# A change to a kernel

A Trainium2 kernel in raw Bass. Each change is traced through the code before it is run; then its result is given, and at the end why.

## The inputs

From the reference program:

~~~python
D_MODEL = 1024
BATCH = 1
SEQ = 512
DEPTH = 2
CHUNK = 64
SUB = 8
EPS = 1e-6
D_FF = 4 * D_MODEL
HALF_MIX = D_MODEL // 2
HG_DK = 128
HG_HEADS = HALF_MIX // 128
HG_DV = HALF_MIX // HG_HEADS
HG_KD = HG_HEADS * HG_DK
HG_VD = HG_HEADS * HG_DV
GLA_HEADS = HALF_MIX // 128
GLA_DV = HALF_MIX // GLA_HEADS
GLA_DK = GLA_DV // 2
GLA_KD = GLA_HEADS * GLA_DK
GLA_VD = GLA_HEADS * GLA_DV
GLA_GATE_RANK = 16
GLA_GATE_TEMP = 16.0
EVEN_SPLITS = (HG_KD, HG_KD, HG_VD, HG_VD, GLA_KD, GLA_KD, GLA_VD, GLA_VD, GLA_GATE_RANK)
EVEN_IN = 2 * HG_KD + 2 * HG_VD + 2 * GLA_KD + 2 * GLA_VD + GLA_GATE_RANK
EVEN_MIX = HG_VD + GLA_VD
MLA_HEADS = D_MODEL // 128
MLA_Q_RANK = 3 * D_MODEL // 8
MLA_KV_RANK = D_MODEL // 4
MLA_NOPE = 128
MLA_ROPE = 64
MLA_V = 128
ODD_SPLITS = (MLA_Q_RANK, MLA_KV_RANK, MLA_ROPE)
ODD_IN = MLA_Q_RANK + MLA_KV_RANK + MLA_ROPE
ROPE_THETA = 10000.0
Q_BLOCK = 128
MAX_POS_OFFSET = 8192
N_EVEN = (DEPTH + 1) // 2
N_ODD = DEPTH // 2
def setup_inputs(seed: int = 0) -> dict:
    key = jax.random.key(seed)
    ks = jax.random.split(key, 18)
    f32 = jnp.float32
    def dense(k, shape):
        return jax.random.normal(k, shape, f32) * shape[-2] ** -0.5
    def gain(k, shape):
        return 1.0 + 0.02 * jax.random.normal(k, shape, f32)
    x = jax.random.normal(ks[0], (BATCH, SEQ, D_MODEL), f32)
    offset = jax.random.randint(ks[1], (BATCH, 1), 0, MAX_POS_OFFSET, dtype=jnp.int32)
    positions = offset + jnp.arange(SEQ, dtype=jnp.int32)[None, :]
    return {
        'x': x,
        'positions': positions,
        'norm_gains': gain(ks[2], (DEPTH, 4, D_MODEL)),
        'ev_w_in': dense(ks[3], (N_EVEN, D_MODEL, EVEN_IN)),
        'hg_lb_table': 0.5 * jax.random.normal(ks[4], (N_EVEN + 1, HG_KD), f32),
        'gla_w_gate': dense(ks[5], (N_EVEN, GLA_GATE_RANK, GLA_KD)),
        'gla_b_gate': 0.1 * jax.random.normal(ks[6], (N_EVEN, GLA_KD), f32),
        'hg_out_norm': gain(ks[7], (N_EVEN, HG_DV)),
        'gla_out_norm': gain(ks[8], (N_EVEN, GLA_DV)),
        'ev_w_out': dense(ks[9], (N_EVEN, EVEN_MIX, D_MODEL)),
        'od_w_in': dense(ks[10], (N_ODD, D_MODEL, ODD_IN)),
        'mla_q_norm': gain(ks[11], (N_ODD, MLA_Q_RANK)),
        'mla_w_uq': dense(ks[12], (N_ODD, MLA_Q_RANK, MLA_HEADS * (MLA_NOPE + MLA_ROPE))),
        'mla_kv_norm': gain(ks[13], (N_ODD, MLA_KV_RANK)),
        'mla_w_ukv': dense(ks[14], (N_ODD, MLA_KV_RANK, MLA_HEADS * (MLA_NOPE + MLA_V))),
        'od_w_out': dense(ks[15], (N_ODD, MLA_HEADS * MLA_V, D_MODEL)),
        'mlp_w1': dense(ks[16], (DEPTH, D_MODEL, D_FF)),
        'mlp_w2': dense(ks[17], (DEPTH, D_FF, D_MODEL)),
    }
def setup_inputs(seed=0):
    import zlib
    import numpy as np
    out = dict(_drawn_inputs(seed))
    spreads = {}
    factors = {'hg_out_norm': 5.228, 'gla_out_norm': 5.345, 'mla_q_norm': 8.0, 'mla_kv_norm': 4.675}
    for name, (base, spread) in spreads.items():
        noise = np.random.default_rng([zlib.crc32(name.encode()), seed]).standard_normal(out[name].shape)
        drawn = base * np.exp(spread * noise) if base else spread * noise
        out[name] = __import__('jax').numpy.asarray(drawn.astype(out[name].dtype))
    for name, factor in factors.items():
        out[name] = (out[name] * factor).astype(out[name].dtype)
    return out
~~~

## The kernel

This version passes the check below. Parts that the changes do not touch are left out, as marked.

~~~python
from contextlib import ExitStack
import concourse.bass as bass
from concourse import mybir
ALU = mybir.AluOpType
ACT = mybir.ActivationFunctionType
F32 = mybir.dt.float32
F32R = mybir.dt.float32r
I32 = mybir.dt.int32
AX_X = mybir.AxisListType.X
P = 128
T = 512
D = 1024
KD = D // P
NT = T // P
# ... lines 15 to 28 left out
V_LB, V_BG, V_HGN, V_GLN, V_QN, V_KVN, V_ROWS = 64, 72, 74, 75, 76, 79, 81
STAGE, SPLIT = 2, 4
# ... lines 31 to 33 left out
PI_IN = 3.1415925
def trunk(nc, x, positions, norm_gains, ev_w_in, hg_lb_table, gla_w_gate, gla_b_gate, hg_out_norm,
# ... lines 36 to 39 left out
    PACK_OF = [0, 0, 1, 1, 2, 3, 4, 5]
    FIRST = [0, 2, 4, 5, 6, 7]
    def gate_col(o):
        return GR + (HEAD[o] - 4) * P if HEAD[o] >= 4 else HG + HEAD[o] * P
    def key_tiles(p):
        kind, a = PACKS[p]
        if kind == "gla":
            return [(("k", p), GK + a * P), (("q", p), GQ + a * P), (("z", p), None)]
        return [(("f", p), HF + a * P), (("q", p), HQ + a * P)]
    def value_tiles(p):
        kind, a = PACKS[p]
        return [(("v", o), (GV + (HEAD[o] - 4) * P) if kind == "gla" else HI + a * P)
                for o in range(8) if PACK_OF[o] == p]
# ... lines 53 to 72 stand in the diff
    tile_of_unit = []
    tile_no = {}
    unit_no = {}
    def add_tile(name, unit=None):
        tile_no[name] = len(tile_no)
        if unit is not None:
            tile_of_unit[unit] = tile_no[name]
    def add_unit(name, loads):
        unit_no[name] = len(units)
        units.append(loads)
        tile_of_unit.append(None)
        return unit_no[name]
# ... lines 85 to 88 left out
    for tile, col, *_ in SLOTS:
        if tile is not None:
            add_tile(tile, None if col is None else add_unit(tile, [((KD, P), 0, P, rows(w, col, col + P))]))
# ... lines 92 to 107 left out
    for what, c0 in (("mv", NOPE), ("mk", 0)):
# ... lines 109 to 140 left out
    with ExitStack() as ctx:
        def sb(name, shape, dt=F32, scope=ctx):
            return scope.enter_context(nc.sbuf_tensor(name, shape, dt))
        def sem(name):
            return ctx.enter_context(nc.semaphore(name))
        xT = sb("xT", [P, KD, T])
        h_hi = sb("h_hi", [P, KD, T], F32R)
        h_lo = sb("h_lo", [P, KD, T], F32R)
# ... lines 149 to 154 left out
        ident = sb("ident", [P, P])
# ... lines 156 to 158 left out
        vec = sb("vec", [P, V_ROWS])
# ... lines 160 to 162 left out
        sq = sb("sq", [P, 2, T])
        tmp = sb("tmp", [P, 2, T])
        rinv = sb("rinv", [P, 2, T])
# ... lines 166 to 168 left out
        with ExitStack() as s2:
            vbuf = sb("vbuf", [P, 4, T], F32, s2)
# ... lines 171 to 179 left out
            ke_t = sb("ke_t", [P, NT - 1, P], F32, s2)
# ... lines 181 to 203 left out
        bank = [ctx.enter_context(nc.psum_tensor(f"bank{b}", [P, T], F32)) for b in range(2)]
        pp = [ctx.enter_context(nc.psum_tensor(f"pp{b}", [P, LEVELS + 1, P], F32)) for b in range(2)]
        po = ctx.enter_context(nc.psum_tensor("po", [P, T], F32))
        misc = ctx.enter_context(nc.psum_tensor("misc", [P, T], F32))
        s_bank = [pp[0][:, 0:4, :], pp[0][:, 4:8, :], pp[1][:, 0:4, :]]
        s_bank = [v.rearrange("p a b -> p (a b)") for v in s_bank]
        t_bank = [pp[1][:, 4:8, :], misc[:, :].rearrange("p (a b) -> p a b", a=4)]
        x_in = [sem(f"x_in{i}") for i in range(4)]
        vec_in, consts_ready, vec_done = sem("vec_in"), sem("consts_ready"), sem("vec_done")
        vec_ready, pos_in, out_stored = sem("vec_ready"), sem("pos_in"), sem("out_stored")
        stage_in = [sem(f"stage_in{s}") for s in range(STAGE)]
        hi_ready, lo_ready = sem("hi_ready"), sem("lo_ready")
        tile_done = sem("tile_done")
        act_chain, dve_chain, pool_chain = sem("act_chain"), sem("dve_chain"), sem("pool_chain")
        x_ready = sem("x_ready")
        y_ready = {j: sem(f"y_ready{j}") for j in (1, 3, 5, 7)}
        sq_ready = [sem(f"sq_ready{j}") for j in range(9)]
        sq_used = [sem(f"sq_used{j}") for j in range(9)]
        r_ready = [sem(f"r_ready{j}") for j in range(9)]
        h_f32, h_high, h_ready = sem("h_f32"), sem("h_high"), sem("h_ready")
        f_sig, f_gate, f_log, b_ready = sem("f_sig"), sem("f_gate"), sem("f_log"), sem("b_ready")
        g_sig, gate_ready, q_ready, k_ready = sem("g_sig"), sem("gate_ready"), sem("q_ready"), sem("k_ready")
        v_ready, ga_ready, d_ready, e_ready = sem("v_ready"), sem("ga_ready"), sem("d_ready"), sem("e_ready")
        xl_ready, ket_done, ket_ready = sem("xl_ready"), sem("ket_done"), sem("ket_ready")
        kv_done, state_ready, p_done, p_read = sem("kv_done"), sem("state_ready"), sem("p_done"), sem("p_read")
        a_ready, o_done, o_sq, o_sum = sem("a_ready"), sem("o_done"), sem("o_sq"), sem("o_sum")
        o_rinv, o_read, mix_f32, mix_high, mix_ready = (sem("o_rinv"), sem("o_read"), sem("mix_f32"),
                                                        sem("mix_high"), sem("mix_ready"))
        c_ready, rope_ready, vt_ready, kt_ready = sem("c_ready"), sem("rope_ready"), sem("vt_ready"), sem("kt_ready")
        sin_arg, sin_ready, qn_ready, qr_ready = sem("sin_arg"), sem("sin_ready"), sem("qn_ready"), sem("qr_ready")
        s_done, nmax_ready, prob_exp, prob_ready = sem("s_done"), sem("nmax_ready"), sem("prob_exp"), sem("prob_ready")
        pt_done, pt_ready, pv_done, att_high, att_ready = (sem("pt_done"), sem("pt_ready"), sem("pv_done"),
                                                           sem("att_high"), sem("att_ready"))
        relu_ready = [sem(f"relu_ready{l}") for l in range(2)]
        hid_f32 = [sem(f"hid_f32_{l}") for l in range(2)]
        hid_high = [sem(f"hid_high{l}") for l in range(2)]
# ... lines 240 to 245 stand in the diff
        def says(name, s, value):
            read[tile_no[name]] = (s, value)
        for k in range(KD):
            says(("x", k), x_ready, k + 1)
            says(("eo", k), y_ready[1], k + 1)
            says(("oo", k), y_ready[5], k + 1)
# ... lines 252 to 256 left out
            if k < 7:
                says(("oi", k), c_ready if k < 5 else kr_read, k + 1 if k < 5 else k - 4)
            says(("mv", k // 4, k % 4), vt_ready, k + 1)
            says(("mk", k // 4, k % 4), kt_ready, k + 1)
            says(("qn", k // 2, k % 2), qn_ready, k + 1)
            says(("qr", k // 2, k % 2), rot_read, k + 1)
# ... lines 263 to 269 stand in the diff
            eng.wait_ge(*read[n])
        def wait_bank(eng, n, i=None):
            if i is None:
                if n >= 2:
                    wait_read(eng, n - 2)
            else:
                s, value = read[n - 2]
                eng.wait_ge(s, value + KD * (i - 1))
        def wait_tile(eng, n, i=0):
            eng.wait_ge(tile_done, n + 1 + 16 * i)
        def split_high(act, u, i=0):
# ... lines 281 to 283 left out
            if u >= SPLIT:
                act.wait_ge(tile_done, tile_of_unit[u - SPLIT] + 1 + 16 * i)
            n = unit_size(u)
            nc.scalar.copy(w_hi[:, u % SPLIT, 0:n], stage[:, u % STAGE, 0:n]).then_inc(hi_ready, 1)
        def split_low(dve, u, i=0):
# ... lines 289 to 292 left out
            nc.vector.tensor_tensor(w_lo[:, u % SPLIT, 0:n], stage[:, u % STAGE, 0:n],
                                    w_hi[:, u % SPLIT, 0:n].bitcast(F32), ALU.subtract).then_inc(lo_ready, 1)
        AHEAD_HI, AHEAD_LO = SPLIT, SPLIT - 1
        class Chain:
            def __init__(self, eng, s):
                self.eng, self.sem, self.n = eng, s, 0
            def link(self, ins, i=0, per=0):
                self.n += 1
                ins.then_inc(self.sem, 1)
                self.eng.wait_ge(self.sem, self.n + per * i)
# ... lines 303 to 309 left out
        def _(sp):
# ... lines 311 to 313 left out
            def stage_free(u, i=0):
                if u >= STAGE:
                    sp.wait_ge(hi_ready, u - STAGE + 1 + 16 * i)
                    sp.wait_ge(lo_ready, u - STAGE + 1 + 16 * i)
            def load(u):
                stage_free(u)
                for shape, c0, c1, src in units[u]:
                    size = shape[0] * shape[1]
                    slot = stage[:, u % STAGE, 0:size].rearrange("p (k c) -> p k c", k=shape[0])
# ... lines 323 to 354 left out
        def _(pool):
            nc.gpsimd.memset(ones[:, :], 1.0).then_inc(consts_ready, 1)
            nc.gpsimd.memset(eps[:, :], EPS).then_inc(consts_ready, 1)
            ch = Chain(pool, pool_chain)
# ... lines 359 to 396 left out
        def _(act):
            ch = Chain(act, act_chain)
# ... lines 399 to 408 left out
            def inv_rms(src, width, slot, ready):
                ch.link(nc.scalar.activation(rinv[:, slot, :], src, ACT.Ln, bias=eps[:, 0:1], scale=1.0 / width))
                nc.scalar.activation(rinv[:, slot, :], rinv[:, slot, :], ACT.Exp, scale=-0.5).then_inc(ready, 1)
            def pre_norm(j, xs, hs):
                for k in range(KD):
# ... lines 414 to 416 left out
                    nc.scalar.activation(sq[:, k % 2, :], xT[:, k, :], ACT.Square).then_inc(sq_ready[j], 1)
                act.wait_ge(sq_used[j], KD)
                inv_rms(misc[:, :], D, 0, r_ready[j])
                for k in range(KD):
                    act.wait_ge(h_f32, hs + k + 1)
                    nc.scalar.copy(h_hi[:, k, :], tmp[:, k % 2, :]).then_inc(h_high, 1)
            def y_square(j, ys, m):
# ... lines 424 to 426 left out
                nc.scalar.activation(sq[:, m % 2, :], y[:, m, :], ACT.Square).then_inc(sq_ready[j], 1)
# ... lines 428 to 440 left out
            nc.scalar.copy(ga_t[:, :], bank[n % 2][0:GATE_RANK, :]).then_inc(ga_ready, 1)
            pump(unit_no[("ga", 0)])
            def decay(p, lv):
# ... lines 444 to 452 left out
                elif lv == LEVELS:
                    nc.scalar.activation(d, d, ACT.Exp, scale=-s).then_inc(e_ready, 1)
                    if p >= 2:
                        act.wait_ge(state_ready, p - 1)
# ... lines 457 to 461 left out
            def evacuate(what, i):
                n = tile_no[(what, i)]
                ps = bank[n % 2][:, :]
                wait_tile(act, n)
                if what in ("q", "k") and i >= 3:
                    act.wait_ge(p_done, NT * FIRST[i - 2])
                if what == "f":
                    act.wait_ge(b_ready, i)
                    nc.scalar.activation(t_f[:, :], ps, ACT.Sigmoid).then_inc(f_sig, 1)
                elif what == "g":
# ... lines 472 to 474 left out
                    nc.scalar.activation(t_g[:, :], ps, ACT.Sigmoid).then_inc(g_sig, 1)
                elif what == "q":
                    scale = 1.0 if PACKS[i][0] == "hg" else GLA_DK ** -0.5
                    nc.scalar.activation(qs[i % 3], ps, ACT.Copy, scale=scale).then_inc(q_ready, 1)
                    if PACKS[i][0] == "hg":
                        act.wait_ge(f_gate, i + 1)
                        nc.scalar.activation(t_f[:, :], t_f[:, :], ACT.Ln).then_inc(f_log, 1)
                elif what == "k":
                    nc.scalar.activation(ks[i % 3], ps, ACT.Copy).then_inc(k_ready, 1)
# ... lines 484 to 489 stand in the diff
                        act.wait_ge(b_ready, i)
                    bg = vec[:, V_BG + i:V_BG + i + 1]
                    nc.scalar.activation(t_f[:, :], ps, ACT.Identity, bias=bg).then_inc(z_read, 1)
                    act.wait_ge(z_read, i + 1)
                    ch.link(nc.scalar.activation(t_g[:, :], t_f[:, :], ACT.Abs))
                    ch.link(nc.scalar.activation(t_g[:, :], t_g[:, :], ACT.Exp, scale=-1.0))
# ... lines 496 to 528 stand in the diff
                        y_square(j, 0, m - 1)
                    wait_tile(act, tile_no[(name, m)])
                    pump(unit_no[(name, m)])
                y_square(j, 0, KD - 1)
                post_norm(j)
            linear_out("eo", 1)
            pre_norm(2, KD, KD)
            def mlp(layer, j):
                n0, u0 = tile_no[("mlp", layer, 0, 0)], unit_no[("mlp", layer, 0, 0)]
                def group(i, last):
                    for m in range(2 * KD):
                        n = n0 + m
                        wait_tile(act, n, i)
                        if m < KD:
                            if m >= 2:
                                act.wait_ge(hid_f32[layer], m - 1 + KD * i)
                            nc.scalar.activation(sq[:, m % 2, :], bank[n % 2][:, :], ACT.Relu).then_inc(relu_ready[layer], 1)
                        if not last or m < 2 * KD - AHEAD_HI or layer == 0:
                            pump(u0 + m, i)
                        if m < KD:
                            act.wait_ge(hid_f32[layer], m + 1 + KD * i)
                            nc.scalar.copy(a_hi[:, m, :], tmp[:, m % 2, :]).then_inc(hid_high[layer], 1)
                        elif last and m > KD:
                            y_square(j, (GROUPS - 1) * KD, m - KD - 1)
                with act.Fori(0, GROUPS - 1) as i:
                    group(i, False)
                group(GROUPS - 1, True)
# ... lines 556 to 559 left out
            for m in range(5):
                n = tile_no[("oi", m)]
                wait_tile(act, n)
                nc.scalar.activation(y[:, m, :], bank[n % 2][:, :], ACT.Copy).then_inc(c_ready, 1)
# ... lines 564 to 566 left out
                nc.scalar.activation(sq[:, m % 2, :], y[:, m, :], ACT.Square).then_inc(sq_ready[8], 1)
# ... lines 568 to 574 left out
            for j, k in enumerate((3, 4, 0, 1, 2)):
                act.wait_ge(h_f32, 3 * KD + j + 1)
                nc.scalar.copy(h_hi[:, k, :], tmp[:, j % 2, :]).then_inc(h_high, 1)
# ... lines 578 to 580 left out
            for what in ("mv", "mk"):
                for g in range(2):
                    for j in range(4):
# ... lines 584 to 586 left out
                        nc.scalar.activation(dst, bank[n % 2][:, :], ACT.Copy).then_inc(
# ... lines 588 to 600 left out
            def att_out(h):
                act.wait_ge(pv_done, h + 1)
                nc.scalar.copy(a_hi[:, h, :], po[:, :]).then_inc(att_high, 1)
# ... lines 604 to 619 left out
        def _(dve):
            ch = Chain(dve, dve_chain)
            def pump(u, i=0):
                split_low(dve, u + AHEAD_LO, i)
            def pre_norm(j, layer, which, hs):
                dve.wait_ge(r_ready[j], 1)
                for k in range(KD + 1):
                    if 2 <= k < KD:
                        dve.wait_ge(h_ready, hs + k - 1)
                    if k < KD:
                        nc.vector.scalar_tensor_tensor(out=tmp[:, k % 2, :], in0=xT[:, k, :], scalar=gain(layer, which, k),
                                                       in1=rinv[:, 0, :], op0=ALU.mult, op1=ALU.mult).then_inc(h_f32, 1)
                    if k >= 1:
                        dve.wait_ge(h_high, hs + k)
                        nc.vector.tensor_tensor(h_lo[:, k - 1, :], tmp[:, (k - 1) % 2, :],
                                                h_hi[:, k - 1, :].bitcast(F32), ALU.subtract).then_inc(h_ready, 1)
# ... lines 636 to 643 left out
            nc.vector.tensor_copy(vec[:, :], misc[:, 0:V_ROWS]).then_inc(vec_ready, 1)
# ... lines 645 to 654 left out
            for k in range(KD):
                n = tile_no[("x", k)]
                wait_tile(dve, n)
                nc.vector.tensor_copy(xT[:, k, :], bank[n % 2][:, :]).then_inc(x_ready, 1)
# ... lines 659 to 663 left out
            def decayed(p, lv):
# ... lines 665 to 668 left out
                if lv < LEVELS:
                    L = 64 >> lv
                    nc.vector.tensor_tensor(halves(x_[:, lv, :], L)[:, :, 0, :], halves(k, L)[:, :, 0, :],
                                            halves(e, L)[:, :, 0, :], ALU.mult)
                    nc.vector.tensor_tensor(halves(x_[:, lv, :], L)[:, :, 1, :], halves(q, L)[:, :, 1, :],
                                            halves(e, L)[:, :, 1, :], ALU.mult).then_inc(xl_ready, 1)
                elif lv == LEVELS:
                    if p >= 1:
                        dve.wait_ge(ket_done, p)
                    nc.vector.tensor_tensor(ke[:, :], k, e, ALU.mult).then_inc(xl_ready, 1)
                else:
                    if p >= 2:
                        dve.wait_ge(o_done, FIRST[p - 1])
                    nc.vector.tensor_tensor(qes[p % 2], q, e, ALU.mult).then_inc(xl_ready, 1)
            def evacuate(what, i):
                n = tile_no[(what, i)]
                if what == "f":
                    a = PACKS[i][1]
                    dve.wait_ge(f_sig, i - 1)
                    ch.link(nc.vector.tensor_scalar(t_f[:, :], t_f[:, :], lbt[:, 5, a:a + 1], lbt[:, 4, a:a + 1],
                                                    ALU.mult, ALU.add))
                    nc.vector.tensor_scalar(ks[i % 3], t_f[:, :], -1.0, 1.0, ALU.mult, ALU.add).then_inc(f_gate, 1)
                elif what == "g":
                    dve.wait_ge(g_sig, i + 1)
                    if i >= GATE_SLOTS:
                        dve.wait_ge(mix_f32, i - GATE_SLOTS + 1)
                    nc.vector.tensor_tensor(y[:, i % GATE_SLOTS, :], bank[n % 2][:, :], t_g[:, :],
                                            ALU.mult).then_inc(gate_ready, 1)
                elif what == "z":
# ... lines 698 to 702 left out
            def cumulate(p):
                dve.wait_ge(f_log, p + 1)
                dve.wait_ge(f_gate, p + 1)
                for c in range(NT):
                    s = slice(c * P, (c + 1) * P)
                    ins = nc.vector.tensor_tensor_scan(b_sb[:, s], ones[:, :], t_f[:, s], 0.0, ALU.mult, ALU.add)
# ... lines 709 to 720 stand in the diff
                dve.wait_ge(mix_high, o + 1)
                nc.vector.tensor_tensor(a_lo[:, HEAD[o], :], sq[:, 1, :], a_hi[:, HEAD[o], :].bitcast(F32),
                                        ALU.subtract).then_inc(mix_ready, 1)
            def update_state(p):
                dve.wait_ge(kv_done, p + 1)
                kv = misc[:, 0:(NT - 1) * P].rearrange("p (c d) -> p c d", c=NT - 1)
                ch.link(nc.vector.tensor_copy(state[:, 0, :], kv[:, 0, :]))
                for cc in range(1, NT - 1):
                    ins = nc.vector.scalar_tensor_tensor(
                        out=state[:, cc, :], in0=state[:, cc - 1, :], scalar=e_last[:, p % 2, cc:cc + 1],
                        in1=kv[:, cc, :], op0=ALU.mult, op1=ALU.add)
                    if cc < NT - 2:
                        ch.link(ins)
                ins.then_inc(state_ready, 1)
# ... lines 735 to 742 stand in the diff
                nc.vector.tensor_tensor(pm, pp[idx % 2][:, :, :].rearrange("p l t -> p (l t)"),
                                        masks[:, :, :].rearrange("p l t -> p (l t)"), ALU.mult).then_inc(p_read, 1)
                dve.wait_ge(p_read, idx + 1)
                nc.vector.tensor_reduce(a_sb[:, idx % 4, :], pm.rearrange("p (l t) -> p t l", l=LEVELS + 1),
# ... lines 747 to 767 stand in the diff
                    wait_tile(dve, n)
                    nc.vector.tensor_copy(y[:, m, :], bank[n % 2][:, :]).then_inc(y_ready[j], 1)
                    pump(unit_no[(name, m)])
                    if name == "eo":
                        n = tile_no[("x2", m)]
                        wait_tile(dve, n)
                        nc.vector.tensor_copy(xT[:, m, :], bank[n % 2][:, :]).then_inc(x2_ready, 1)
            def mlp(layer, j):
                n0, u0 = tile_no[("mlp", layer, 0, 0)], unit_no[("mlp", layer, 0, 0)]
                nc.vector.memset(y[:, :, :], 0.0).then_inc(y_zero[layer], 1)
                dve.wait_ge(y_zero[layer], 1)
                def group(i, last):
                    for m in range(2 * KD):
                        n = n0 + m
                        if m < KD:
                            dve.wait_ge(relu_ready[layer], m + 1 + KD * i)
                            if m >= 2:
                                dve.wait_ge(hid_ready[layer], m - 1 + KD * i)
                            nc.vector.tensor_tensor(tmp[:, m % 2, :], sq[:, m % 2, :], bank[n % 2][:, :],
                                                    ALU.mult).then_inc(hid_f32[layer], 1)
                        else:
                            wait_tile(dve, n, i)
                            nc.vector.tensor_tensor(y[:, m - KD, :], y[:, m - KD, :], bank[n % 2][:, :],
                                                    ALU.add).then_inc(y_ready[j], 1)
                        if not last or m < 2 * KD - AHEAD_LO or layer == 0:
                            pump(u0 + m, i)
                        if m < KD:
                            dve.wait_ge(hid_high[layer], m + 1 + KD * i)
                            nc.vector.tensor_tensor(a_lo[:, m, :], tmp[:, m % 2, :], a_hi[:, m, :].bitcast(F32),
                                                    ALU.subtract).then_inc(hid_ready[layer], 1)
                with dve.Fori(0, GROUPS - 1) as i:
                    group(i, False)
                group(GROUPS - 1, True)
# ... lines 801 to 810 left out
            for dst, turn in ((sind, 0.0), (cosd, 0.25)):
# ... lines 812 to 822 left out
                ins = nc.vector.tensor_scalar(r_, r_, PI_IN, -PI_IN, ALU.min, ALU.max)
                if turn == 0.0:
                    ch.link(ins)
            ins.then_inc(sin_arg, 1)
# ... lines 827 to 829 left out
            def latents():
                order = ((3, V_KVN, 1), (4, V_KVN + 1, 1), (0, V_QN, 0), (1, V_QN + 1, 0), (2, V_QN + 2, 0))
                for j in range(6):
                    if 2 <= j < 5:
                        dve.wait_ge(h_ready, 3 * KD + j - 1)
                    if j < 5:
                        k, g, slot = order[j]
                        dve.wait_ge(r_ready[8], 1 if slot == 1 else 2)
                        nc.vector.scalar_tensor_tensor(out=tmp[:, j % 2, :], in0=y[:, k, :], scalar=vec[:, g:g + 1],
                                                       in1=rinv[:, slot, :], op0=ALU.mult, op1=ALU.mult).then_inc(h_f32, 1)
# ... lines 840 to 881 left out
            for j in range(4 * MLA_HEADS + 2):
# ... lines 883 to 889 left out
                if 1 <= j <= 4 * MLA_HEADS:
# ... lines 891 to 894 left out
                    nc.vector.tensor_scalar(prob[:, i % 3, 0:width], prob[:, i % 3, 0:width], stat[:, 2, i:i + 1], None,
                                            ALU.mult).then_inc(prob_ready, 1)
# ... lines 897 to 910 left out
            for m in range(2 * NT):
                n = tile_no[("out", m)]
                wait_tile(dve, n)
                nc.vector.tensor_copy(y[:, m, :], bank[n % 2][:, :]).then_inc(out_ready, 1)
        @block.tensor
        def _(pe):
            def mm3(dst, wh, wl, xh, xl_, first, last):
                nc.tensor.matmul(dst, wh, xl_, start=first, stop=False)
                nc.tensor.matmul(dst, wl, xh, start=False, stop=False)
                return nc.tensor.matmul(dst, wh, xh, start=False, stop=last)
            def slot(u, cols):
                n = unit_size(u)
                return (w_hi[:, u % SPLIT, 0:n].rearrange("p (k c) -> p k c", c=cols),
                        w_lo[:, u % SPLIT, 0:n].rearrange("p (k c) -> p k c", c=cols))
            def feature_tile(u, n, src_hi, src_lo, ready=None, base=0, i=None, kt=KD, k0=0, cols=P, c0=0, width=P, order=None):
                wh, wl = slot(u, cols)
                pe.wait_ge(lo_ready, u + 1 + (0 if i is None else 16 * (i - 1)))
                wait_bank(pe, n, i)
                for j, k in enumerate(order or range(kt)):
                    if ready is not None:
                        pe.wait_ge(ready, base + j + 1)
                    c = slice(c0, c0 + width)
                    ins = mm3(bank[n % 2][0:width, :], wh[:, k, c], wl[:, k, c], src_hi[:, k0 + k, :],
                              src_lo[:, k0 + k, :], j == 0, j == kt - 1)
                ins.then_inc(tile_done, 1)
            def sum_squares(j, k, total=KD, dst=misc, first=None, last=None):
                pe.wait_ge(sq_ready[j], k + 1)
                nc.tensor.matmul(dst[:, :], ones[:, :], sq[:, k % 2, :], start=(k == 0 if first is None else first),
                                 stop=(k == total - 1 if last is None else last)).then_inc(sq_used[j], 1)
# ... lines 940 to 944 left out
            nc.tensor.transpose(misc[:, 0:V_ROWS], vrows[:, :], ident[0:V_ROWS, 0:V_ROWS]).then_inc(vec_done, 1)
            for k in range(KD):
# ... lines 947 to 949 left out
                for t in range(NT):
                    ins = nc.tensor.transpose(bank[n % 2][:, t * P:(t + 1) * P], x_tok[:, t, k * P:(k + 1) * P], ident[:, :])
                ins.then_inc(tile_done, 1)
            pe.wait_ge(vec_ready, 1)
            norm_sums(0)
            n, u = tile_no[("ga", 0)], unit_no[("ga", 0)]
            feature_tile(u, n, h_hi, h_lo, h_ready, 0, cols=GATE_RANK, width=GATE_RANK)
            def project(tile, col):
                n = tile_no[tile]
                what, i = tile
                if what == "z":
                    pe.wait_ge(ga_ready, 1)
                    wait_bank(pe, n)
# ... lines 963 to 981 stand in the diff
                return slice(first, first + w_)
            def pairs(o, c):
                p, idx, r, s = PACK_OF[o], o * NT + c, head_rows(o), slice(c * P, (c + 1) * P)
                pe.wait_ge(xl_ready, (p + 1) * (LEVELS + 2))
                if idx >= 2:
                    pe.wait_ge(p_read, idx - 1)
                for lv in range(LEVELS):
                    nc.tensor.matmul(pp[idx % 2][:, lv, :], xls[p % 2][r, lv, s], xls[p % 2][r, lv, s],
                                     start=True, stop=True)
                nc.tensor.matmul(pp[idx % 2][:, LEVELS, :], ks[p % 3][r, s], qs[p % 3][r, s], start=True,
                                 stop=True).then_inc(p_done, 1)
            def outputs(o, c):
                p, idx, r, s = PACK_OF[o], o * NT + c, head_rows(o), slice(c * P, (c + 1) * P)
                if c == 0:
                    pe.wait_ge(v_ready, o + 1)
                    if o >= 1:
                        pe.wait_ge(o_read, o)
                pe.wait_ge(a_ready, idx + 1)
                ins = nc.tensor.matmul(po[:, s], vbuf[:, o % 4, s], a_sb[:, idx % 4, :], start=True, stop=(c == 0))
                if c >= 1:
                    pe.wait_ge(state_ready, p + 1)
# ... lines 1003 to 1017 stand in the diff
            def chunk_states(p):
# ... lines 1019 to 1052 stand in the diff
                                 order=HEAD if name == "eo" else None)
                    if m >= 1:
                        sum_squares(j, m - 1)
                    if name == "eo":
                        n = tile_no[("x2", m)]
                        pe.wait_ge(x_again, 16)
                        wait_bank(pe, n)
                        for t in range(NT):
                            ins = nc.tensor.transpose(bank[n % 2][:, t * P:(t + 1) * P],
                                                      x_tok[:, t, m * P:(m + 1) * P], ident[:, :])
                        ins.then_inc(tile_done, 1)
                sum_squares(j, KD - 1)
            def mlp(layer, j, hs):
                n0, u0 = tile_no[("mlp", layer, 0, 0)], unit_no[("mlp", layer, 0, 0)]
                def group(g, i=None, last=False):
                    n, u = n0 + 2 * KD * g, u0 + 2 * KD * g
                    for m in range(KD):
                        feature_tile(u + m, n + m, h_hi, h_lo, h_ready if g == 0 and m == 0 else None, hs, i)
                    for m in range(KD, 2 * KD):
                        ready = hid_ready[layer] if m == KD else None
                        feature_tile(u + m, n + m, a_hi, a_lo, ready, KD * (g if i is None else i), i)
                        if last and m > KD:
                            sum_squares(j, m - KD - 1)
                group(0)
                with pe.Fori(1, GROUPS - 1) as i:
                    group(1, i)
                group(GROUPS - 1, last=True)
                sum_squares(j, KD - 1)
            linear_out("eo", 1, mix_ready)
# ... lines 1082 to 1086 left out
            for m in range(7):
                feature_tile(unit_no[("oi", m)], tile_no[("oi", m)], h_hi, h_lo, h_ready if m == 0 else None, 2 * KD)
# ... lines 1089 to 1094 left out
            for g in range(2):
                u = unit_no[("mv", g)]
                wh, wl = slot(u, T)
                pe.wait_ge(lo_ready, u + 1)
                for t in range(NT):
# ... lines 1100 to 1102 left out
                    for k in range(KV_RANK_T):
                        pe.wait_ge(h_ready, 3 * KD + k + 1)
                        ins = mm3(bank[n % 2][:, :], h_hi[:, 3 + k, s], h_lo[:, 3 + k, s], wh[:, k, :], wl[:, k, :],
                                  k == 0, k == KV_RANK_T - 1)
                    ins.then_inc(tile_done, 1)
# ... lines 1108 to 1131 left out
            def transposes(j):
# ... lines 1133 to 1135 left out
                for kb in range(j % 4 + 1):
                    ins = nc.tensor.transpose(t_bank[j % 2][:, kb, :], prob[:, j % 3, kb * P:(kb + 1) * P], ident[:, :])
                ins.then_inc(pt_done, 1)
            def values(h):
# ... lines 1140 to 1142 left out
                for kb in range(NT):
                    ins = nc.tensor.matmul(po[:, kb * P:T], v_tok[:, kb, h * P:(h + 1) * P], p_t[:, kb, kb * P:T],
# ... lines 1145 to 1164 left out
            for m in range(2 * NT):
# ... lines 1166 to 1169 left out
                for k in range(4):
                    ins = nc.tensor.transpose(bank[n % 2][:, k * P:(k + 1) * P],
# ... lines 1172 to 1191 left out
~~~

## The check

Each version is built for the chip and then run in the instruction-level simulator with its race detector on. The run must end, and the outputs must be finite and agree with the reference within bounds. A version can fail by a data race, a semaphore race, a deadlock, NaN or inf, wrong values, a read of memory that it has not written, or a refusal by the build. The simulator fills memory that was never written with NaN and refuses most reads of bytes that still belong to an earlier tile.

## Change 1, to the kernel above

~~~diff
--- before.py
+++ after.py
@@ -53,20 +53,33 @@
     GATES = [(), (), (0, 1), (2, 3), (4,), (5,), (6, 7), ()]
     SLOTS = []
     for st in range(8):
-        todo = []
-        if st < 6:
-            todo += key_tiles(st)
-        todo += [(("g", o), gate_col(o)) for o in GATES[st]]
-        if 1 <= st < 7:
-            todo += value_tiles(st - 1)
+        values = value_tiles(st - 1) if 1 <= st < 7 else []
+        turned = [(("w", o), None) for (_, o), _ in values]
+        keys = key_tiles(st) if st < 6 else []
+        gates = [(("g", o), gate_col(o)) for o in GATES[st]]
+        todo = values + (keys or gates)[:1] + turned + (keys + gates)[1:]
         items = [(st - 1, lv) for lv in range(LEVELS + 2)] if 1 <= st < 7 else []
         groups = [(o, c) for o in range(8) if PACK_OF[o] == st - 2 for c in range(NT)] if st >= 2 else []
-        n = max(len(todo), 1)
-        todo += [(None, None)] * (n - len(todo))
+        todo = todo or [(None, None)] * NT
+        long_ = [i for i, (tile, col) in enumerate(todo) if col is not None or tile is None]
+        n = len(long_)
         for i, (tile, col) in enumerate(todo):
-            SLOTS.append((tile, col, items[i * len(items) // n:(i + 1) * len(items) // n],
-                          groups[i * len(groups) // n:(i + 1) * len(groups) // n],
-                          st if i == n - 1 and st < 6 else None))
+            a, b = (long_.index(i), long_.index(i) + 1) if i in long_ else (0, 0)
+            SLOTS.append((tile, col, items[a * len(items) // n:b * len(items) // n],
+                          groups[a * len(groups) // n:b * len(groups) // n],
+                          st if i == len(todo) - 1 and st < 6 else None))
+    SLOTS += [(None, None, [], [], None)] * 4
+    OUTPUTS, SQUARES, SUMS, MIXES = [[[] for _ in SLOTS] for _ in range(4)]
+    pending = []
+    for i, (tile, col, _, groups, _) in enumerate(SLOTS):
+        if col is not None or tile is None:
+            OUTPUTS[i] = pending
+            pending = groups
+            for o, c in OUTPUTS[i]:
+                if c == NT - 1:
+                    SQUARES[i].append(o)
+                    SUMS[min(i + 2, len(SLOTS) - 3)].append(o)
+                    MIXES[min(i + 3, len(SLOTS) - 2)].append(o)
     def rows(w, c0, c1):
         return w[:, c0:c1].rearrange("(k p) c -> p k c", p=P)
     units = []
@@ -240,6 +253,7 @@
         hid_ready = [sem(f"hid_ready{l}") for l in range(2)]
         y_zero = [sem(f"y_zero{l}") for l in range(2)]
         x_again, x2_ready = sem("x_again"), sem("x2_ready")
+        v_raw = sem("v_raw")
         z_read, kr_read, rot_read = sem("z_read"), sem("kr_read"), sem("rot_read")
         out_ready = sem("out_ready")
         read = {}
@@ -263,7 +277,7 @@
         says(("ga", 0), ga_ready, 1)
         for (what, i) in [t for t, *_ in SLOTS if t is not None]:
             says((what, i), *{"f": (f_sig, i - 1), "g": (gate_ready, i + 1), "q": (q_ready, i + 1),
-                              "k": (k_ready, i + 1), "z": (z_read, i + 1), "v": (v_ready, i + 1)}[what])
+                              "k": (k_ready, i + 1), "z": (z_read, i + 1), "v": (v_raw, i + 1), "w": (v_ready, i + 1)}[what])
         for k in range(KD):
             says(("x2", k), x2_ready, k + 1)
         def wait_read(eng, n):
@@ -484,6 +498,8 @@
                 elif what == "v":
                     if i >= 4:
                         act.wait_ge(o_done, i - 3)
+                    nc.scalar.activation(vbuf[:, i % 4, :], ps, ACT.Copy).then_inc(v_raw, 1)
+                elif what == "w":
                     nc.scalar.activation(vbuf[:, i % 4, :], ps, ACT.Copy).then_inc(v_ready, 1)
                 elif what == "z":
                     if i >= 1:
@@ -496,33 +512,38 @@
                     nc.scalar.activation(t_g[:, :], t_g[:, :], ACT.Ln, bias=1.0).then_inc(f_log, 1)
             def head_square(o):
                 act.wait_ge(o_done, o + 1)
+                if o >= 1:
+                    act.wait_ge(o_sum, o)
+                    act.wait_ge(mix_ready, o)
                 nc.scalar.activation(sq[:, 0, :], po[:, :], ACT.Square).then_inc(o_sq, 1)
+                nc.scalar.activation(sq[:, 1, :], po[:, :], ACT.Copy).then_inc(o_read, 1)
             def head_norm(o):
                 act.wait_ge(o_sum, o + 1)
+                if o >= 1:
+                    act.wait_ge(mix_f32, o)
                 inv_rms(misc[:, :], P, 0, o_rinv)
+            def head_high(o):
                 act.wait_ge(mix_f32, o + 1)
                 nc.scalar.copy(a_hi[:, HEAD[o], :], sq[:, 1, :]).then_inc(mix_high, 1)
-            def group(o, c):
-                p = PACK_OF[o]
-                if c == 0 and FIRST[p] == o:
-                    act.wait_ge(ket_done, p + 1)
-                    nc.scalar.activation(ke_t[:, :, :].rearrange("p c d -> p (c d)"), misc[:, 0:(NT - 1) * P],
-                                         ACT.Copy).then_inc(ket_ready, 1)
-                if c == 0 and o >= 1:
-                    head_square(o - 1)
-                if c == 1 and o >= 1:
-                    head_norm(o - 1)
-            for tile, col, items, groups, end in SLOTS:
+            for i, (tile, col, items, groups, end) in enumerate(SLOTS):
                 if tile is not None:
                     evacuate(*tile)
                     if col is not None:
                         pump(unit_no[tile])
                 for p, lv in items:
                     decay(p, lv)
+                for o in SUMS[i]:
+                    head_norm(o)
+                for o in MIXES[i]:
+                    head_high(o)
+                for o in SQUARES[i]:
+                    head_square(o)
                 for o, c in groups:
-                    group(o, c)
-            head_square(7)
-            head_norm(7)
+                    p = PACK_OF[o]
+                    if c == 0 and FIRST[p] == o:
+                        act.wait_ge(ket_done, p + 1)
+                        nc.scalar.activation(ke_t[:, :, :].rearrange("p c d -> p (c d)"), misc[:, 0:(NT - 1) * P],
+                                             ACT.Copy).then_inc(ket_ready, 1)
             def linear_out(name, j):
                 for m in range(KD):
                     if m >= 1:
@@ -709,12 +730,9 @@
                 ins.then_inc(b_ready, 1)
             def head_gate(o):
                 dve.wait_ge(o_rinv, o + 1)
-                if o >= 1:
-                    dve.wait_ge(mix_ready, o)
                 g = V_HGN if HEAD[o] < 4 else V_GLN
-                nc.vector.scalar_tensor_tensor(out=sq[:, 1, :], in0=po[:, :], scalar=vec[:, g:g + 1],
-                                               in1=rinv[:, 0, :], op0=ALU.mult, op1=ALU.mult).then_inc(o_read, 1)
-                dve.wait_ge(o_read, o + 1)
+                ch.link(nc.vector.scalar_tensor_tensor(out=sq[:, 1, :], in0=sq[:, 1, :], scalar=vec[:, g:g + 1],
+                                                       in1=rinv[:, 0, :], op0=ALU.mult, op1=ALU.mult))
                 dve.wait_ge(gate_ready, o + 1)
                 nc.vector.tensor_tensor(sq[:, 1, :], sq[:, 1, :], y[:, o % GATE_SLOTS, :], ALU.mult).then_inc(mix_f32, 1)
             def head_low(o):
@@ -735,8 +753,6 @@
             def group(o, c):
                 idx = o * NT + c
                 pm = tmp[:, :, :].rearrange("p a t -> p (a t)")
-                if c == 1 and o >= 1:
-                    head_gate(o - 1)
                 dve.wait_ge(p_done, idx + 1)
                 if idx >= 1:
                     dve.wait_ge(a_ready, idx)
@@ -747,21 +763,21 @@
                                         AX_X, ALU.add).then_inc(a_ready, 1)
                 if c == 1 and FIRST[PACK_OF[o]] == o:
                     update_state(PACK_OF[o])
-                if c == 1 and o >= 1:
-                    head_low(o - 1)
-            for tile, col, items, groups, end in SLOTS:
+            for i, (tile, col, items, groups, end) in enumerate(SLOTS):
                 if tile is not None:
                     evacuate(*tile)
                     if col is not None:
                         pump(unit_no[tile])
+                for o in MIXES[i]:
+                    head_gate(o)
                 for p, lv in items:
                     decayed(p, lv)
                 if end is not None:
                     cumulate(end)
+                for o in MIXES[i]:
+                    head_low(o)
                 for o, c in groups:
                     group(o, c)
-            head_gate(7)
-            head_low(7)
             def linear_out(name, j):
                 for m in range(KD):
                     n = tile_no[(name, m)]
@@ -963,19 +979,15 @@
                     nc.tensor.matmul(bank[n % 2][:, :], w_gate[:, i * P:(i + 1) * P], ga_t[:, :], start=True,
                                      stop=True).then_inc(tile_done, 1)
                     return
-                u = unit_no[tile]
-                if what != "v":
-                    feature_tile(u, n, h_hi, h_lo)
+                if what == "w":
+                    pe.wait_ge(v_raw, i + 1)
+                    wait_bank(pe, n)
+                    for t in range(NT):
+                        ins = nc.tensor.transpose(bank[n % 2][:, t * P:(t + 1) * P],
+                                                  vbuf[:, i % 4, t * P:(t + 1) * P], ident[:, :])
+                    ins.then_inc(tile_done, 1)
                     return
-                wh, wl = slot(u, P)
-                pe.wait_ge(lo_ready, u + 1)
-                wait_bank(pe, n)
-                for t in range(NT):
-                    s = slice(t * P, (t + 1) * P)
-                    for k in range(KD):
-                        ins = mm3(bank[n % 2][:, s], h_hi[:, k, s], h_lo[:, k, s], wh[:, k, :], wl[:, k, :],
-                                  k == 0, k == KD - 1)
-                ins.then_inc(tile_done, 1)
+                feature_tile(unit_no[tile], n, h_hi, h_lo)
             def head_rows(o):
                 w_ = P if HEAD[o] < 4 else GLA_DK
                 first = (o - FIRST[PACK_OF[o]]) * w_
@@ -1003,15 +1015,17 @@
                     ins = nc.tensor.matmul(po[:, s], state[r, c - 1, :], qes[p % 2][r, s], start=False, stop=True)
                 if c == NT - 1:
                     ins.then_inc(o_done, 1)
+            misc_read = []
             def head_sum(o):
                 pe.wait_ge(o_sq, o + 1)
+                pe.wait_ge(*misc_read[-1])
+                misc_read.append((o_rinv, o + 1))
                 nc.tensor.matmul(misc[:, :], ones[:, :], sq[:, 0, :], start=True, stop=True).then_inc(o_sum, 1)
             def transpose_keys(p):
                 pe.wait_ge(xl_ready, (p + 1) * (LEVELS + 2))
-                if p >= 1:
-                    pe.wait_ge(state_ready, p)
-                if FIRST[p] >= 2:
-                    pe.wait_ge(o_rinv, FIRST[p] - 1)
+                if misc_read:
+                    pe.wait_ge(*misc_read[-1])
+                misc_read.append((ket_ready, p + 1))
                 for c in range(NT - 1):
                     ins = nc.tensor.transpose(misc[:, c * P:(c + 1) * P], ke[:, c * P:(c + 1) * P], ident[:, :])
                 ins.then_inc(ket_done, 1)
@@ -1019,34 +1033,28 @@
                 heads = [o for o in range(8) if PACK_OF[o] == p]
                 pe.wait_ge(ket_ready, p + 1)
                 pe.wait_ge(v_ready, heads[-1] + 1)
-                if FIRST[p] >= 1:
-                    pe.wait_ge(o_rinv, FIRST[p])
+                pe.wait_ge(*misc_read[-1])
+                misc_read.append((state_ready, p + 1))
                 for c in range(NT - 1):
                     s = slice(c * P, (c + 1) * P)
                     for o in heads:
                         r = head_rows(o)
                         ins = nc.tensor.matmul(misc[r, s], ke_t[:, c, r], vbuf[:, o % 4, s], start=True, stop=True)
                 ins.then_inc(kv_done, 1)
-            def group(o, c):
-                first = FIRST[PACK_OF[o]] == o
-                if c == 1 and o >= 1:
-                    head_sum(o - 1)
-                if c == 0 and first:
-                    transpose_keys(PACK_OF[o])
-                pairs(o, c)
-                if c == 1 and first:
-                    chunk_states(PACK_OF[o])
-                if c >= 1:
-                    outputs(o, c - 1)
-                elif o >= 1:
-                    outputs(o - 1, NT - 1)
-            for tile, col, items, groups, end in SLOTS:
+            for i, (tile, col, items, groups, end) in enumerate(SLOTS):
                 if tile is not None:
                     project(tile, col)
+                for o, c in OUTPUTS[i]:
+                    outputs(o, c)
+                for o in SUMS[i]:
+                    head_sum(o)
                 for o, c in groups:
-                    group(o, c)
-            outputs(7, NT - 1)
-            head_sum(7)
+                    first = FIRST[PACK_OF[o]] == o
+                    if c == 0 and first:
+                        transpose_keys(PACK_OF[o])
+                    pairs(o, c)
+                    if c == 1 and first:
+                        chunk_states(PACK_OF[o])
             def linear_out(name, j, ready):
                 for m in range(KD):
                     feature_tile(unit_no[(name, m)], tile_no[(name, m)], a_hi, a_lo, ready if m == 0 else None,
~~~

### Trace

1. The hunks in order.
 - SLOTS: each stage becomes values, one key or gate, turned `w` tiles, then the rest. Only "long" slots carry items and groups. Four empty slots are appended. New tables are OUTPUTS, SQUARES, SUMS and MIXES.
 - New semaphore `v_raw`; `says` gains `w`, and `v` now points at `v_raw`.
 - ScalarE evacuate: `v` writes `vbuf[:, i % 4]` with `v_raw`, and `w` rewrites it with `v_ready`.
 - ScalarE head work: `head_square` gains waits on `o_sum` and `mix_ready` and copies `po` to `sq[:, 1]` (`o_read`). `head_norm` waits `mix_f32`. `head_high` is split off. The loop runs by slot tables.
 - VectorE: `head_gate` works in place on `sq[:, 1]` and loses its `mix_ready` and `o_read` waits; `head_gate` and `head_low` go by MIXES.
 - PE project: `v` uses `feature_tile`, and `w` transposes `vbuf` into a bank.
 - PE: `misc_read` orders uses of the `misc` bank; the loop uses OUTPUTS and SUMS.

2. Slot numbering. Packs 0 and 1 are the "gla" pairs: `(f_sig, i - 1)` makes f2 the first `f`, and `PACK_OF` gives two heads to each of the first two packs.
 - st0 is 0 k0, 1 q0, 2 z0.
 - st1 is 3 v0, 4 v1, 5 k1, 6 w0, 7 w1, 8 q1, 9 z1.
 - st2 is 10 v2, 11 v3, 12 f2, 13 w2, 14 w3, 15 q2, 16 g0, 17 g1.
 - st3 is 18 v4, 19 f3, 20 w4, 21 q3, 22 g2, 23 g3.
 - st4 is 24 v5, 25 f4, 26 w5, 27 q4, 28 g4.
 - st5 is 29 to 33, st6 is 34 v7, 35 g6, 36 w7, 37 g7, st7 is 38 to 41, and the extras are 42 to 45.

3. Groups, as idx = 4*o + c. In st2, n = 6 and eight groups cut at 0, 1, 2, 4, 5, 6, 8: 0@10, 1@11, 2 and 3@12, 4@15, 5@16, 6 and 7@17. In st3, n = 5 with cuts 0, 1, 3, 4, 6, 8: 8@18, 9 and 10@19, 11@21, 12 and 13@22, 14 and 15@23. In st4, 16 to 19 fall at 24, 25, 27, 28. In st7, 28 to 31 fall at 38 to 41.

4. OUTPUTS is the previous long slot's groups. The last output of each head therefore falls at: head 0 @15, head 1 @18, head 2 @22, head 3 @24, head 4 @29, head 5 @34, head 6 @38, head 7 @42. SUMS are two later and MIXES three later: head 0 17/18, head 1 20/21, head 2 24/25, head 3 26/27, head 7 clamped to 43/44.

5. Is the two-step value path sound? `feature_tile` leaves features by tokens in the bank, ScalarE copies it, PE waits `pe.wait_ge(v_raw, i + 1)`, and each transposed block is tokens by features, the former layout. The overwrite by `w` follows `wait_tile(act, n)`, so PE has read the slot. Readers wait `v_ready`. The transpose reads SBUF fp32 and writes 512 fp32 columns, one bank. For v4, `act.wait_ge(o_done, 1)` needs the output at slot 15, which precedes slot 18.

6. Does the `misc` chain hold at its start? `transpose_keys(0)`@10 appends ket_ready 1. `chunk_states(0)`@11 waits it and appends state_ready 1. `head_sum(0)`@17 waits state_ready 1 and appends o_rinv 1. `transpose_keys(1)`@18 waits o_rinv 1, raised by `head_norm(0)`@17 after its chained Ln has read `misc`. Each overwrite follows the reader of the previous contents.

7. Heads 0 and 1, by hand. At slot 18 ScalarE runs `decay(2, 0)`, then `head_high(0)`, then `head_square(1)`. VectorE at 18 runs `head_gate(0)` (o_rinv 1 from slot 17), the item, then `head_low(0)`, raising `mix_ready` to 1 after `mix_high` 1. `head_square(1)` waits `o_done` 2, `o_sum` 1 and `mix_ready` 1, and all three are reachable because `head_high(0)` comes first in the ScalarE slot. At slot 21 head 1 mixes, taking `mix_ready` to 2. Head 2 squares at 22 and needs `mix_ready` 2, which is already coming.

8. Head 3 squares at slot 24. Is `mix_ready` 3 reachable by then? `head_square(3)` executes `act.wait_ge(mix_ready, o)` with o = 3. The third increment belongs to `head_low(2)`, in VectorE's `for o in MIXES[i]` at i = 25. That function first does `dve.wait_ge(mix_high, o + 1)`, a wait for 3. The third `mix_high` comes from `head_high(2)`, in ScalarE's own MIXES loop at slot 25.
 ScalarE's instruction stream has slot 24 before slot 25, and `head_square(3)` holds it at 24. VectorE can reach `head_gate(2)` at 25 only as far as other inputs allow, and `head_low(2)` can never pass. The circle is ScalarE `head_square(3)` → VectorE `head_low(2)` → ScalarE `head_high(2)`, which sits behind the first.

9. Could the count be off by one? Head 2's last group 11 sits alone at q3, slot 21; its output moves to the next long slot, g2 at 22, and 22 + 3 = 25. Head 3's groups 14 and 15 sit at g3, slot 23, and move to v5 at 24, because w4 is the only short slot in st3 and lies before both. The gap between the two squares is two slots while the mix needs three. No other printed line raises `mix_ready` or `mix_high`. A change in st0 to st2 lengths shifts all indices equally.

10. Remaining places, briefly. Later heads have gaps of at least four slots (24 to 29, 29 to 34, 34 to 38, 38 to 42), so only this pair is short. `sq[:, 1]` has a single slot, so the wait is a real buffer dependence; dropping it is not a matter of counting. `head_gate` reading `sq[:, 1]` follows `o_rinv`, issued on ScalarE behind the copy; the Trainium skill's ScalarE page does not settle what a race detector credits there, but the PSUM page calls that queue strict FIFO.

11. Weighing. Steps 5 to 7 show the earlier slots ordered by printed waits. The circle in step 8 is independent of timing and is met by every schedule at stage 4. A wait cycle between ScalarE and VectorE is forecast, ending in a deadlock.

Verdict before the run: it deadlocks (chance of passing: 3 in 100).

### Result

The version deadlocked.

~~~text
DeadlockException: Deadlock detected!
simulate(): machine quiescent with 15 timeline(s) still parked — deadlock:
  Core 0: ACT waits for DVE, DVE waits for ACT.
  The program has branches, so an instruction said to be still to come may never run.
  Core 0: ACT is stuck at I-1097 (Activation, kernel.py:518): mix_ready (Sem180) is 2 and must be >= 3. DVE I-2763 (TensorTensor, kernel.py:740) would add 1, but co
~~~

## Trying a fix

Step 8 found this: ACT's stuck Activation is `head_square(3)`, whose `mix_ready` is 2 and must be >= 3; DVE's TensorTensor is `head_low(2)`. The message is cut after "but co". Drawing SUMS and MIXES one slot nearer puts `head_high(2)` at 24, before the square.

~~~diff
--- before.py
+++ after.py
@@ -79,6 +79,6 @@
                 if c == NT - 1:
                     SQUARES[i].append(o)
-                    SUMS[min(i + 2, len(SLOTS) - 3)].append(o)
-                    MIXES[min(i + 3, len(SLOTS) - 2)].append(o)
+                    SUMS[min(i + 1, len(SLOTS) - 3)].append(o)
+                    MIXES[min(i + 2, len(SLOTS) - 2)].append(o)
     def rows(w, c0, c1):
         return w[:, c0:c1].rearrange("(k p) c -> p k c", p=P)
~~~

Head 2 sums at 23 and mixes at 24, where `head_high(2)` precedes `head_square(3)`. Mixing still follows its norm by one slot. The new risk is `misc`: head sums 1, 3, 4, 5 and 6 now fall between `transpose_keys` and `chunk_states`. `misc_read` orders each by `ket_ready`, then `o_rinv`, without a circle. Every gate precedes its mix. Left-out waits, and races in later heads that the deadlock hid, remain possible. Chance of passing: 85 in 100.

The patched version passed the check.

The run confirms the patched schedule in the simulator (the patched version was not run on a chip), and no left-out wait closed another circle. The patch cures the fault and adds no wait. It gives up one slot of distance between square and mix for heads 0 to 6, although only head 2 needed it; head 7 was already clamped to 43 and 44. The printed code shows no second place to mend.

## Why change 1 failed

The rule comes from the code: a wait must not precede, on its own in-order queue, the instruction its increment depends on. Before the change, `group(o, c)` on ScalarE squared head `o - 1` at c == 0 and normed it at c == 1, with the copy that raises `mix_high` inside `head_norm`, so all of one head's work on ScalarE preceded the next head's square. The old `head_square` did not wait for `mix_ready` either; the change added that wait and moved the copy to `head_high`, three slots after the square. A chip would be harmed: the debugging page of the Trainium skill names an unsatisfiable set of semaphore waits as a cause of hangs (not run).

The trace in hindsight. The trace's forecast was right, and step 8 decided it; step 9's recount of the slots holds too. The recounted squares are 15, 18, 22, 24, 29, 34, 38 and 42; only 22 to 24 leaves less than three slots.

Step 8 leaves open where VectorE parks: f4's wait for `f_sig` 3 in slot 25 stops it at the latest, before `head_low(2)`, because ScalarE raises that count in its own slot 25, behind `head_square(3)`. The circle it names is still real.

Step 10's doubt, `head_gate` reading `sq[:, 1]` without an `o_read` wait, stands unchanged in the patched version, so the checker accepts it there. The kinds in `PACKS`, whose definition is left out, step 2 inferred from printed lines.

To carry over. When a change moves work into fixed slot offsets on several in-order queues, tabulate the slots for every head and check for each wait that every instruction of the waiting queue on which its increment depends, directly or through other queues, stands before the wait, especially where two heads finish closest together.
